# A change to a kernel

A Trainium2 kernel in raw Bass. Each change is traced through the code before it is run; then its result is given, and at the end why.

## The inputs

From the reference program:

~~~python
D_MODEL = 1024
BATCH = 1
SEQ = 128
DEPTH = 2
DEC_BATCH = 1
DEC_SEQ = 512
PAST_LEN = 128
GRID_W = 64
H_A = 6
DA = 32
V_A = 2 * DA
W_B = 256
CONV_W = 3
H_C = 6
NOPE_C = 64
ROPE_C = 32
QK_C = NOPE_C + ROPE_C
V_C = 64
Q_RANK = 192
KV_RANK = 128
IN_COLS = 2 * H_A * 2 * DA + H_A * V_A + 3 * W_B + Q_RANK + KV_RANK + ROPE_C
MIX_W = H_A * V_A + W_B + H_C * V_C
D_FF = 2816
N_EXPERTS = 8
TOP_K = 2
MOE_FF = 1024
N_DENSE = (DEPTH + 1) // 2
N_MOE = DEPTH // 2
ROPE_THETA = 10000.0
Q_BLOCK = 128
EPS = 1e-6
F32 = jnp.float32
kernel_name = 'hybrid_diffattn_shortconv_mla_denoise_step'
~~~

The reference program's inputs, by name, type and shape:

~~~text
x_prompt: float32 [1, 128, 1024]
x_sample: float32 [1, 512, 1024]
cache_diff_k: float32 [1, 2, 128, 6, 2, 32]
cache_diff_v: float32 [1, 2, 128, 6, 64]
cache_mla_ckv: float32 [1, 2, 128, 128]
cache_mla_krope: float32 [1, 2, 128, 32]
c: float32 [1, 1024]
c_ctx: float32 [1024]
w_ada: float32 [2, 1024, 6144]
b_ada: float32 [2, 6144]
norm_mix: float32 [2, 1024]
norm_ffn: float32 [2, 1024]
w_in: float32 [2, 1024, 2272]
qnorm_a: float32 [2, 32]
knorm_a: float32 [2, 32]
lambda_q1: float32 [2, 32]
lambda_k1: float32 [2, 32]
lambda_q2: float32 [2, 32]
lambda_k2: float32 [2, 32]
subln_a: float32 [2, 64]
conv_w: float32 [2, 3, 256]
conv_b: float32 [2, 256]
norm_qa: float32 [2, 192]
w_qb: float32 [2, 192, 576]
norm_kva: float32 [2, 128]
w_kb: float32 [2, 128, 384]
w_vb: float32 [2, 128, 384]
qnorm_c: float32 [2, 96]
knorm_c: float32 [2, 96]
w_out: float32 [2, 1024, 1024]
ffn_w_gate: float32 [1, 1024, 2816]
ffn_w_up: float32 [1, 1024, 2816]
ffn_w_down: float32 [1, 2816, 1024]
router_w: float32 [1, 1024, 8]
moe_w_gate: float32 [1, 8, 1024, 1024]
moe_w_up: float32 [1, 8, 1024, 1024]
moe_w_down: float32 [1, 8, 1024, 1024]
~~~

## The kernel

This version passes the check below. Parts that the changes do not touch are left out, as marked.

~~~python
import math
from contextlib import ExitStack
import numpy as np
import concourse.bass as bass
from concourse import mybir
P = 128
D_MODEL, KC = 1024, 8
CTX, LAT = 128, 512
TOK = CTX + LAT
NT = TOK // P
HALF = TOK // 2
DEPTH = 2
HEADS = 6
DA, VA_W = 32, 64
NOPE, ROPE_W = 64, 32
QK = NOPE + ROPE_W
Q_RANK, KV_RANK = 192, 128
QR = Q_RANK // 2
A_W = HEADS * 2 * DA
W_B = 256
C_W = Q_RANK + KV_RANK + ROPE_W
# ... lines 22 to 26 left out
EPS = 1e-6
KEYS = 5 * P
KT_TILES = 6
# ... lines 30 to 42 left out
R_MIX, R_FFN, R_BADA, R_CW, R_CB, R_QA, N_ROWS = 0, 8, 16, 64, 70, 72, 74
G_QA, G_KA, G_SUB, G_KV, G_QC, G_KC, G_W = 0, 32, 64, 128, 256, 352, 448
M_SHIFT1, M_SCALE1, M_GATE1, M_SHIFT2, M_SCALE2, M_GATE2 = 0, 8, 16, 24, 32, 40
NORMS = 31
# ... lines 47 to 54 left out
class Chain:
    def __init__(self, engine, sem):
        self.engine, self.sem, self.n, self.offset = engine, sem, 0, 0
    def then(self, instruction):
        self.n += 1
        instruction.then_inc(self.sem, 1)
        self.engine.wait_ge(self.sem, self.n + self.offset)
# ... lines 62 to 67 left out
def trunk_program(nc, I, O):
# ... lines 69 to 72 left out
    with ctx:
        def at(name, shape, offset, dt=f32):
            return nc.alloc_sbuf_tensor_at(name, shape, dt, offset=nc_base + offset)
        OFF_X, OFF_RAW, OFF_SPLIT, OFF_H = 0, 20480, 53248, 86016
        OFF_R = OFF_H + 40960
        OFF_QC, OFF_E, OFF_OB = OFF_R + 35328, OFF_R + 46848, OFF_R + 62208
        OFF_U = OFF_R + 67328
        OFF_CN = OFF_U + 3200
# ... lines 81 to 87 left out
        KCn = at("KCn", [P, KT_TILES, HEADS, QK], OFF_H + 18432)
# ... lines 89 to 92 left out
        QA = at("QA", [P, NT, A_W], OFF_R)
        KA = at("KA", [P, KT_TILES, A_W], OFF_R + 7680)
        VA = at("VA", [P, KT_TILES, 2, A_W], OFF_R + 16896, f32r)
        rope_a = at("rope_a", [P, A_W], OFF_R + 16896)
        QC = at("QC", [P, NT, HEADS, QK], OFF_QC)
# ... lines 98 to 105 left out
        rstdT = at("rstdT", [P, TOK], OFF_U)
        sqn = at("sqn", [P, HEADS * QK], OFF_U)
        CC = at("CC", [P, KV_RANK + ROPE_W], OFF_U + 2560)
        HM = at("HM", [P, 2, TOK], OFF_U + 5120)
        CN = at("CN", [P, NT, C_W], OFF_CN)
# ... lines 111 to 133 left out
        def small(name, width, dt=f32):
            t = at(name, [P, width], s_off[0], dt)
            s_off[0] += -(-width * 4 // 32) * 32
            return t
        ident, ones = small("ident", P), small("ones", P)
        MOD = small("MOD", DEPTH * 48 * 2)[:, :].rearrange("p (l m v) -> p l m v", l=DEPTH, v=2)
        GS = small("GS", DEPTH * 2 * KC * 2)[:, :].rearrange("p (l n k v) -> p l n k v", l=DEPTH, n=2, v=2)
        VEC = small("VEC", DEPTH * N_ROWS)[:, :].rearrange("p (l r) -> p l r", l=DEPTH)
        ROPE = small("ROPE", 4 * 64)[:, :].rearrange("p (t s d) -> p t s d", t=4, s=2)
# ... lines 143 to 151 stand in the diff
        names = ("const_ready small_loaded x_loaded x_turned x_stored vec_turned vec_stored silu_c "
# ... lines 153 to 159 stand in the diff
                 "subln_done mix_turned mix_hi mix_lo conv_hi conv_lo act_ready act_hi act_lo "
                 "router_loaded router_hi router_lo logits_ready top_ready top_exp comb_ready comb_turned comb_stored "
                 "y_turned y_storedA y_storedB dve act pool iota_ready").split()
        S = {n: ctx.enter_context(nc.semaphore(n)) for n in names}
# ... lines 164 to 170 left out
            return 16 * (n // RAW_SLOTS + 1) + extra
        def layer_rounds(l):
# ... lines 173 to 178 stand in the diff
        @block.sync
        def _(sp):
            def free_slot(n, value=None):
# ... lines 182 to 186 left out
                else:
                    sp.wait_ge(S["split_lo"], m - N_ADA + 1 + (0 if value is None else value))
# ... lines 189 to 270 left out
        def _(pool):
            ch = Chain(pool, S["pool"])
            nc.gpsimd.memset(ones[:, :], 1.0).then_inc(S["const_ready"], 1)
            nc.gpsimd.memset(VR[:, :, :], 0.0).then_inc(S["const_ready"], 1)
# ... lines 275 to 281 stand in the diff
            for l in range(DEPTH):
                for col, name, n in ((G_QA, "qnorm_a", DA), (G_KA, "knorm_a", DA), (G_SUB, "subln_a", VA_W),
                                     (G_KV, "norm_kva", KV_RANK), (G_QC, "qnorm_c", QK), (G_KC, "knorm_c", QK)):
                    pool.dma_start(GR[:, l, col:col + n], I[name][l:l + 1, :].broadcast_to([P, n])).then_inc(
                        S["lam_in"], 16)
                for i, name in enumerate(("lambda_q1", "lambda_k1", "lambda_q2", "lambda_k2")):
                    pool.dma_start(LB[:, l, i, :], I[name][l:l + 1, :].broadcast_to([P, DA])).then_inc(
# ... lines 289 to 291 left out
            def gain_rope(l, buf, t, groups, d, col, scratch, rotate):
# ... lines 293 to 295 left out
                if not rotate:
                    ins.then_inc(S["roped"], 1)
# ... lines 298 to 303 left out
                for s in range(2):
                    ins = nc.gpsimd.tensor_tensor(
                        out[:, :, :, s, :], pairs[:, :, :, 1 - s, :],
                        sin[:, :, s, :].unsqueeze(1).broadcast_to([P, groups, 2, 8]), ALU.mult)
                ch.then(ins)
                ch.then(nc.gpsimd.tensor_tensor(tail, tail, cos.unsqueeze(1).broadcast_to([P, groups, ROPE_W]),
# ... lines 310 to 333 stand in the diff
                    if g == 1 and t == 0:
                        pool.wait_ge(S["roped"], l * 21 + NT + 1)
                        pool.dma_start(O["new_diff_k"][0, l].rearrange("s h c d -> s (h c d)"),
                                       KA[:, 0, :]).then_inc(S["stores"], 16)
                        stores += 16
                pool.wait_ge(S["roped"], l * 21 + 2 * NT)
                pool.wait_ge(S["cache_loaded"], (l + 1) * 64)
                for t in range(KT_TILES):
                    if t < NT:
                        pool.wait_ge(S["proj_free"], l * 20 + 2 * NT + t + 1)
                    if t == 0:
                        pool.dma_start(O["new_diff_v"][0, l].rearrange("s h e -> s (h e)"),
                                       VN[:, 0, :]).then_inc(S["stores"], 16)
                        stores += 16
                    ch.then(nc.gpsimd.tensor_copy(VA[:, t, 0, :], VN[:, t, :]))
# ... lines 349 to 377 stand in the diff
                dst = O["y_prompt"][0] if t == 0 else O["y_sample"][0, (t - 1) * P:t * P]
                pool.dma_start(dst, xn[:, t, :]).then_inc(S["stores"], 16)
                stores += 16
            pool.wait_ge(S["stores"], stores)
        N_ROW_LOADS = 10 * DEPTH + 1
        def unit_width(l, k):
            if U_QKV <= k < U_LATENT:
                return 4 * (A_W if k < U_QKV + 6 else C_W)
# ... lines 386 to 392 stand in the diff
            split_hi(base + 3)
            split_hi(base + 4)
            act.wait_ge(set_free[0], products_before(base, 0) + 2)
            if l:
                act.wait_ge(S["stores"], l * 64)
            act.dma_start(KA[:, 5, :], I["cache_diff_k"][0, l].rearrange("s h c d -> s (h c d)")).then_inc(
# ... lines 399 to 401 left out
            act.dma_start(CC[:, 0:KV_RANK], I["cache_mla_ckv"][0, l]).then_inc(S["cache_loaded"], 16)
            act.dma_start(CC[:, KV_RANK:], I["cache_mla_krope"][0, l]).then_inc(S["cache_loaded"], 16)
            for g in range(4):
                split_hi(base + U_QKV + 2 * g + 2)
                for t in range(NT):
# ... lines 407 to 411 left out
                    dst, w = ((QA[:, t, :], A_W), (KA[:, t, :], A_W), (VN[:, t, :], A_W), (CN[:, t, :], C_W))[g]
                    A.copy(dst, PS[:, m % 8, 0:w]).then_inc(S["proj_free"], 1)
                    if g < 2:
# ... lines 415 to 428 stand in the diff
            act.wait_ge(S["v_split"], 6 * (l + 1))
            def turned_hi(t):
                act.wait_ge(S["ct_turned"], l * KT_TILES + t + 1)
                bank = PS[:, t % 2, :]
                if t < NT:
                    for j in range(2):
                        A.activation(CQT[t % 2][:, 0, j, :], bank[0:QR, j * P:(j + 1) * P], ACT.Identity,
                                     scale=VEC[0:QR, l, R_QA + j:R_QA + j + 1])
                A.copy(CKT[t % 2][:, 0, :], bank[:, 2 * P:3 * P]).then_inc(S["ct_hi"], 1)
            turned_hi(0)
            for t in range(KT_TILES):
# ... lines 440 to 448 left out
                A.copy(VC[:, t, 0, :], PS[:, 5, 0:A_W]).then_inc(S["lat_k"], 1)
                if t < NT:
                    act.wait_ge(S["lat_q"], l * NT + t + 1)
                    squares(QC[:, t, :, :], HEADS * QK, HEADS).then_inc(S["nsq_ready"], 1)
                    nsq[0] += 1
# ... lines 454 to 459 stand in the diff
            def head_items(comps, head, item0, score0):
                def exps(ti):
                    par = (head + ti) % 2
                    cols = KEYS if TILE_ORDER[ti] else P
                    for c in range(comps):
                        slot = c if comps == 2 else par
                        act.wait_ge(S["max_ready"], score0 + comps * ti + c + 1)
# ... lines 467 to 471 left out
                        A.activation(out, src, ACT.Exp, bias=NM[:, 2 * par + c:2 * par + c + 1],
                                     accum_out=SM[:, 2 * par + c:2 * par + c + 1]).then_inc(S["exp_ready"], 1)
                exps(0)
                for ti in range(NT):
                    if ti + 1 < NT:
# ... lines 477 to 483 stand in the diff
                    h = i * 2 + s
                    item0 = h * NT + l * 60
                    for buf, stack, rows in ((QA, QS[s], (0, 2)), (KA, KS, (0, 1))):
                        src = buf[:, :, bass.ds(h * 2 * DA, 2 * DA)].rearrange("p t (c d) -> p t c d", c=2)
# ... lines 488 to 490 left out
                    for g in (0, 2, 4):
# ... lines 492 to 495 left out
                        A.copy(dst[:, first:first + n], PS[:, 0, 0:n]).then_inc(S["turnA"], 1)
                    head_items(2, s, item0, h * 10 + l * 90)
            with act.Fori(0, HEADS // 2) as i:
                for s in range(2):
                    h = i * 2 + s
                    item0 = h * NT + l * 60 + 30
                    act.wait_ge(S["o_ready"], item0)
                    A.copy(CS[:, 0:NT, :], QC[:, :, bass.ds(h, 1), :].rearrange("p t a d -> p t (a d)")).then_inc(
                        S["lstack_q"], 1)
                    for g in range(3):
                        act.wait_ge(S["lturned"], h * 3 + l * 18 + g + 1)
                        n = min(512, 11 * P - 512 * g)
                        A.copy(LT[s][:, 0, 512 * g:512 * g + n], PS[0:QK, g % 2, 0:n]).then_inc(S["lt_hi"], 1)
                    head_items(1, s, item0, h * NT + l * 90 + 60)
            act.wait_ge(S["o_stored"], (l + 1) * 60)
            split_hi(base + U_OUT)
            A.copy(MIX[:, 0, 3:5, :], CONV[:, :, :]).then_inc(S["conv_hi"], 1)
# ... lines 513 to 518 stand in the diff
                A.copy(MIX[:, 0, 5 * i:5 * i + 3, t * P:(t + 1) * P],
                       PS[:, i, 0:3 * P].rearrange("p (c n) -> p c n", c=3)).then_inc(S["mix_hi"], 1)
            for k in range(1, 6):
                split_hi(base + U_OUT + k)
            if l == 1:
# ... lines 524 to 526 left out
                A.copy(RWS[:, 0, :], RW[:, :]).then_inc(S["router_hi"], 1)
        def ffn_act(A, act, l, base, split_hi):
            rounds, tail = layer_rounds(l)
            acts0 = 0 if l == 0 else 4 * DENSE_ROUNDS + TAIL_PAIRS
            def round_(r, u0, pairs, extra, ahead):
                d_pairs, d_u = extra
                for k in range(2 * pairs + 4):
                    if k < 2 * pairs:
# ... lines 535 to 540 left out
                        else:
# ... lines 542 to 547 left out
                            A.copy(ACTB[:, 0, 2 * j:2 * j + 2, :], AT[:, :, :]).then_inc(S["act_hi"], 1)
# ... lines 549 to 559 left out
        def _(act):
            A = nc.scalar
            def split_hi(u, r=None):
# ... lines 563 to 569 left out
                if k == U_LATENT:
                    qw = 2 * HEADS * QK
                    A.copy(WL[0:QR, 0, 0:qw], src[0:QR, 0:qw])
                    A.copy(WL[:, 0, qw:SMALL_W], src[:, qw:SMALL_W]).then_inc(S["split_hi"], 1)
                    return
                w = unit_width(int(u >= LAYER_U[1]), k)
                A.copy(split[u % 2][:, 0, 0:w], src[:, 0:w]).then_inc(S["split_hi"], 1)
            act.wait_ge(S["vec_stored"], 1)
            A.activation(CSIL, CSIL, ACT.Silu).then_inc(S["silu_c"], 1)
# ... lines 579 to 584 stand in the diff
            def squares(src, n, g=None, accum=None):
                if nsq[0]:
                    act.wait_ge(S["nsq_used"], nsq[0])
# ... lines 588 to 593 stand in the diff
                    q = 2 * l + norm
                    if q == 0:
# ... lines 596 to 600 left out
                            act.wait_ge(set_free[s], products_before(last, s))
                    for kc in range(KC):
# ... lines 603 to 608 stand in the diff
                        act.wait_ge(S["hm_ready"], q * KC + kc + 1)
                        for v, a, b in V_RANGES:
                            sh = MOD[:, l, (M_SHIFT1, M_SHIFT2)[norm] + kc, v:v + 1]
# ... lines 612 to 618 stand in the diff
                            A.activation(GT[:, :, 1:2], GT[:, :, 0:1], ACT.Exp).then_inc(S["top_exp"], 1)
                        ffn_act(A, act, l, base, split_hi)
# ... lines 621 to 645 stand in the diff
                bank = PS[:, t % 2, :]
                if t < NT:
# ... lines 648 to 654 left out
            for t in range(KT_TILES):
                if t + 1 < KT_TILES:
                    turned_lo(t + 1)
# ... lines 658 to 667 stand in the diff
                    for c in range(comps):
                        slot = c if comps == 2 else par
                        dve.wait_ge(S["scored"], score0 + comps * ti + c + 1)
# ... lines 671 to 677 left out
                for ti in range(NT):
# ... lines 679 to 682 left out
                    dve.wait_ge(S["exp_ready"], score0 + comps * (ti + 1))
                    ch.then(V.reciprocal(RC[:, 2 * par:2 * par + comps], SM[:, 2 * par:2 * par + comps]))
                    if comps == 2:
                        ch.then(V.tensor_scalar(CNEG[:, par:par + 1], RC[:, 2 * par + 1:2 * par + 2],
                                                SM[:, 2 * par:2 * par + 1], LAM[:, l:l + 1], ALU.mult, ALU.mult))
                        V.scalar_tensor_tensor(out=E[:, par, 0, 0:cols], in0=E[:, par, 1, 0:cols],
                                               scalar=CNEG[:, par:par + 1], in1=E[:, par, 0, 0:cols],
                                               op0=ALU.mult, op1=ALU.add).then_inc(S["w_ready"], 1)
                    dve.wait_ge(S["pt_hi"], item0 + ti + 1)
                    V.tensor_tensor(PTL[:, 0:cols], PSF[:, 3072:3072 + cols], PTH[:, 0:cols].bitcast(f32),
                                    ALU.subtract).then_inc(S["pt_lo"], 1)
                    dve.wait_ge(S["o_ready"], item0 + ti + 1)
                    V.tensor_scalar(store(TILE_ORDER[ti]), PS[:, par, 0:VA_W],
                                    RC[:, 2 * par:2 * par + 1], None, ALU.mult).then_inc(S["o_stored"], 1)
            dve.wait_ge(S["roped"], (l + 1) * 21)
            dve.wait_ge(S["cache_loaded"], (l + 1) * 64)
            with dve.Fori(0, HEADS // 2) as i:
                start = ch.begin(i * 20)
                for s in range(2):
# ... lines 702 to 709 left out
                    for g in (1, 3, 5):
# ... lines 711 to 713 left out
                        V.tensor_copy(dst[:, first:first + 512], PS[:, 1, :]).then_inc(S["turnB"], 1)
# ... lines 715 to 717 left out
            with dve.Fori(0, HEADS // 2) as i:
                start = ch.begin(i * 10)
                for s in range(2):
                    h = i * 2 + s
                    dve.wait_ge(S["o_ready"], h * NT + l * 60 + 30)
                    V.tensor_copy(CS[:, NT:, :], KCn[:, :, bass.ds(h, 1), :].rearrange("p t a d -> p t (a d)")).then_inc(
# ... lines 724 to 732 left out
                ch.end(start, 10, HEADS // 2)
            dve.wait_ge(S["o_stored"], (l + 1) * 60)
            split_lo(base + U_OUT)
# ... lines 736 to 745 stand in the diff
                V.tensor_tensor(MIX[:, 1, 5 * i:5 * i + 3, t * P:(t + 1) * P],
                                PS[:, i, 0:3 * P].rearrange("p (c n) -> p c n", c=3),
                                MIX[:, 0, 5 * i:5 * i + 3, t * P:(t + 1) * P].bitcast(f32), ALU.subtract).then_inc(
                    S["mix_lo"], 1)
# ... lines 750 to 755 stand in the diff
            for t in range(NT):
                ch.then(V.max(TOP[:, t, :], LG[:, t, :]))
                ch.then(V.max_index(IDX[:, t, :], TOP[:, t, :], LG[:, t, :]))
# ... lines 759 to 769 left out
            V.tensor_tensor(CB[:, 0, :, :], CB[:, 0, :, :], CB[:, 1, :, :], ALU.add).then_inc(S["comb_ready"], 1)
# ... lines 771 to 774 left out
        def ffn_dve(V, dve, ch, l, base, split_lo, gated_add):
            rounds, tail = layer_rounds(l)
            acts0 = 0 if l == 0 else 4 * DENSE_ROUNDS + TAIL_PAIRS
            def round_(r, e, u0, pairs, extra, ahead):
                d_pairs, d_u = extra
                n_units = 2 * pairs + 4
                for k in range(n_units):
                    if k < 2 * pairs:
                        j = k // 2
                        if k % 2:
# ... lines 785 to 788 left out
                            V.tensor_tensor(at_, sg, PS[:, 4:8, 0:HALF], ALU.mult).then_inc(set_free[1], 1)
                            dve.wait_ge(set_free[1], sets(u0 + k, r, 1) + 1)
                            if l == 1:
                                w = COMB[:, e:e + 1, :] if r is None else COMB[:, bass.ds(e, 1), :]
                                V.tensor_tensor(AT[:, :, :], AT[:, :, :], w.broadcast_to([P, 2, TOK]),
                                                ALU.mult).then_inc(S["act_ready"], 1)
# ... lines 795 to 812 left out
        def _(dve):
            V = nc.vector
            ch = Chain(dve, S["dve"])
            def split_lo(u, r=None):
                n = N_ADA + u
                dve.wait_ge(S["split_hi"], u + 1 + (0 if r is None else r * ROUND))
                k = u - LAYER_U[1] if u >= LAYER_U[1] else u
                src = raw[n % RAW_SLOTS]
                if k == U_LATENT:
                    qw = 2 * HEADS * QK
                    V.tensor_tensor(WL[0:QR, 1, 0:qw], src[0:QR, 0:qw], WL[0:QR, 0, 0:qw].bitcast(f32), ALU.subtract)
                    V.tensor_tensor(WL[:, 1, qw:SMALL_W], src[:, qw:SMALL_W], WL[:, 0, qw:SMALL_W].bitcast(f32),
                                    ALU.subtract).then_inc(S["split_lo"], 1)
                    return
                w = unit_width(int(u >= LAYER_U[1]), k)
                V.tensor_tensor(split[u % 2][:, 1, 0:w], src[:, 0:w], split[u % 2][:, 0, 0:w].bitcast(f32),
                                ALU.subtract).then_inc(S["split_lo"], 1)
# ... lines 830 to 853 left out
            for l in range(DEPTH):
                dve.wait_ge(S["ada_used"], (l + 1) * ADA_UNITS)
                bias = VEC[:, l, R_BADA:R_BADA + 48].unsqueeze(2).broadcast_to([P, 48, 2])
                ch.then(V.tensor_tensor(MOD[:, l, :, :], PS[:, 3 + l, 0:96].rearrange("p (m v) -> p m v", v=2),
                                        bias, ALU.add))
                for norm, m in ((0, M_SCALE1), (1, M_SCALE2)):
# ... lines 860 to 864 left out
                    else:
                        ch.then(ins)
            dve.wait_ge(S["mod_ready"], 1)
# ... lines 868 to 886 stand in the diff
                        for v, a, b in HALVES[hf]:
                            k = chunks + c
                            x = xT[:, k, hf * HALF + a:hf * HALF + b]
                            ins = V.scalar_tensor_tensor(out=x, in0=PS[:, 4 * (u % 2) + 2 * c + hf, a:b],
                                                         scalar=MOD[:, l, gate + k, v:v + 1], in1=x,
                                                         op0=ALU.mult, op1=ALU.add)
                ins.then_inc(set_free[u % 2], 1)
            for l in range(DEPTH):
# ... lines 895 to 904 stand in the diff
                                dve.wait_ge(S["h_lo"], q * KC + kc - 1)
                            for v, a, b in V_RANGES:
# ... lines 907 to 920 left out
                    if norm == 0:
# ... lines 922 to 925 left out
                        V.tensor_tensor(uu, uu, PS[:, 4:8, 0:HALF], ALU.mult).then_inc(set_free[1], 1)
                        dve.wait_ge(set_free[1], products_before(base, 1) + 1)
                        split_lo(base + 3)
                        for c in range(2):
# ... lines 930 to 932 left out
                            for a, b, w in ((0, CTX, CTX), (CTX, TOK, GRID_W)):
# ... lines 934 to 937 left out
                                ch.then(V.scalar_tensor_tensor(out=dst[:, :, 0:w - 1], in0=src[:, :, 1:w],
                                                               scalar=tap[2], in1=dst[:, :, 0:w - 1], op0=ALU.mult,
                                                               op1=ALU.add))
                        dve.wait_ge(S["unit_used"], base + 3)
# ... lines 942 to 948 stand in the diff
                            gated_add(l, M_GATE1, u, 2 * j)
                            split_lo(u + 2)
# ... lines 951 to 957 left out
        def mixer_pe(T, pe, l, base, turn, product):
# ... lines 959 to 964 left out
            for g in range(4):
                w_ = A_W if g < 3 else C_W
                for half in range(2):
                    u = base + U_QKV + 2 * g + half
                    pe.wait_ge(S["split_lo"], u + 1)
# ... lines 970 to 983 left out
            def turn_c(t):
                if t >= 2:
                    pe.wait_ge(S["ct_lo"], l * KT_TILES + t - 1)
                if t < NT:
                    pe.wait_ge(S["nsq_used"], l * NORMS + 2 * NT + t + 1)
                    for j in range(2):
                        turn(PS[0:QR, t % 2, j * P:(j + 1) * P], CN[:, t, j * QR:(j + 1) * QR])
                    kv = CN[:, t, Q_RANK:Q_RANK + KV_RANK]
                else:
                    pe.wait_ge(S["cache_loaded"], (l + 1) * 64)
                    kv = CC[:, 0:KV_RANK]
                turn(PS[:, t % 2, 2 * P:3 * P], kv).then_inc(S["ct_turned"], 1)
            pe.wait_ge(S["split_lo"], base + U_LATENT + 1)
# ... lines 997 to 1021 left out
            def head_items(comps, head, item0, score0, scores, V, v_at):
                def score(ti):
                    par = (head + ti) % 2
                    t = TILE_ORDER[ti]
                    for c in range(comps):
                        slot = c if comps == 2 else par
                        if comps * ti + c >= 2:
                            pe.wait_ge(S["exp_ready"], score0 + comps * ti + c - 1)
# ... lines 1030 to 1033 left out
                for ti in range(NT):
# ... lines 1035 to 1037 left out
                    if comps == 2:
                        pe.wait_ge(S["w_ready"], item0 - l * 30 + ti + 1)
                    else:
                        pe.wait_ge(S["exp_ready"], score0 + ti + 1)
# ... lines 1042 to 1045 left out
                    pe.wait_ge(S["pt_lo"], item0 + ti + 1)
                    if ti >= 2:
                        pe.wait_ge(S["o_stored"], item0 + ti - 1)
                    for j in range(n):
                        tile_ = 1 + j if t else 0
                        for pt, s_ in ((PTH, 0), (PTH, 1), (PTL, 0)):
                            ins = T.matmul(PS[:, par, 0:VA_W], pt[:, j * P:(j + 1) * P],
# ... lines 1053 to 1067 stand in the diff
                                       stack[:, j % tiles, j // tiles, :, :].rearrange("p a d -> p (a d)"))
                        ins.then_inc(S["turned"], 1)
                    pe.wait_ge(S["turnA"], h * 3 + l * 18 + 3)
                    pe.wait_ge(S["turnB"], h * 3 + l * 18 + 3)
# ... lines 1072 to 1077 left out
            with pe.Fori(0, HEADS // 2) as i:
                for s in range(2):
# ... lines 1080 to 1088 stand in the diff
                    pe.wait_ge(S["lt_lo"], h * 3 + l * 18 + 3)
                    def scores(c, t, hf, out, s=s):
                        first = TOK + (P + hf * HALF if t else 0)
# ... lines 1092 to 1098 left out
            pe.wait_ge(S["o_stored"], (l + 1) * 60)
# ... lines 1100 to 1152 left out
        def _(pe):
# ... lines 1154 to 1156 left out
            def product(u, k_chunks, A, r=None, cols=256):
                pe.wait_ge(S["split_lo"], u + 1 + (0 if r is None else r * ROUND))
# ... lines 1159 to 1177 left out
            pe.wait_ge(S["small_loaded"], 16 * (2 + 6 * DEPTH))
# ... lines 1179 to 1195 left out
            for l in range(DEPTH):
                base = LAYER_U[l]
                for norm in range(2):
                    q = 2 * l + norm
                    for kc in range(KC):
# ... lines 1201 to 1204 left out
                        ins.then_inc(S["sq_used"], 1)
# ... lines 1206 to 1242 left out
    arrays, I, O = {}, {}, {}
# ... lines 1244 to 1246 left out
        I[name] = nc.dram_tensor("in_" + name, a.shape, mybir.dt.from_np(a.dtype), kind="ExternalInput").ap()
# ... lines 1248 to 1250 left out
    for name, shape in _OUTPUTS:
# ... lines 1252 to 1255 left out
~~~

## The check

Each version is built for the chip and then run in the instruction-level simulator with its race detector on. The run must end, and the outputs must be finite and agree with the reference within bounds. A version can fail by a data race, a semaphore race, a deadlock, NaN or inf, wrong values, a read of memory that it has not written, or a refusal by the build. The simulator fills memory that was never written with NaN and refuses most reads of bytes that still belong to an earlier tile.

## Change 1, to the kernel above

~~~diff
--- before.py
+++ after.py
@@ -143,9 +143,9 @@
         GR = small("GR", DEPTH * G_W)[:, :].rearrange("p (l g) -> p l g", l=DEPTH)
         CSIL = small("CSIL", 2 * KC)[:, :].rearrange("p (v k) -> p k v", v=2)
         LAM, LTMP = small("LAM", DEPTH), small("LTMP", DEPTH * 2)
-        SS, SSC = small("SS", 12), small("SSC", 2)
+        SS, SSC = small("SS", 24), small("SSC", 4)
         NM, SM, RC, CNEG = small("NM", 4), small("SM", 4), small("RC", 4), small("CNEG", 2)
-        iota8, minus_half = small("iota8", 8), small("minus_half", 1)
+        iota8, eps = small("iota8", 8), small("eps", 1)
         assert nc_base + s_off[0] <= nc.sbuf_usable_end, (nc_base + s_off[0], nc.sbuf_usable_end)
         PS = ctx.enter_context(nc.psum_tensor("PS", [P, 8, 512], f32))
         PSF = PS[:, :, :].rearrange("p b n -> p (b n)")
@@ -153,7 +153,7 @@
                  "ada_used mod_ready lam_in lam_summed lam_exp setup_done "
                  "split_hi split_lo unit_used sq_ready sq_used hm_ready h_hi h_lo "
                  "setA_free setB_free proj_ready proj_free "
-                 "nsq_ready nsq_used means_ready rms_ready x_means x_rstd normed roped v_split cache_loaded stores "
+                 "nsq_ready nsq_used root_ready x_root eps_ready normed roped v_split cache_loaded stores "
                  "ct_turned ct_hi ct_lo lat_ready lat_q lat_k v_lo subln_gained "
                  "stack_hi stack_lo turned turnA turnB scored max_ready exp_ready w_ready pt_ready "
                  "pt_hi pt_lo o_ready o_stored lstack_q lstack_k lturned lt_hi lt_lo "
@@ -173,6 +173,7 @@
             return (DENSE_ROUNDS, TAIL_PAIRS) if l == 0 else (EXPERTS, 0)
         V_RANGES = [(0, 0, CTX), (1, CTX, TOK)]
         HALVES = [[(0, 0, CTX), (1, CTX, HALF)], [(1, 0, HALF)]]
+        root_at = [l * NORMS + m + 1 for l in range(DEPTH) for m in range(NORMS) if not 2 * NT <= m < 3 * NT]
         def sets(u, r, parity):
             n = products_before(u, parity)
             return n if r is None else r * (ROUND // 2) + n
@@ -275,7 +276,7 @@
             ch.then(nc.gpsimd.memset(ident[:, :], 0.0))
             nc.gpsimd.affine_select(out=ident[:, :], in_=ident[:, :], compare_op=ALU.not_equal, fill=1.0, base=0,
                                     pattern=[[-1, P]], channel_multiplier=1).then_inc(S["const_ready"], 1)
-            nc.gpsimd.memset(minus_half[:, :], -0.5).then_inc(S["iota_ready"], 1)
+            nc.gpsimd.memset(eps[:, :], EPS).then_inc(S["eps_ready"], 1)
             for e in range(8):
                 nc.gpsimd.memset(iota8[:, e:e + 1], float(e)).then_inc(S["iota_ready"], 1)
             n_rows = 0
@@ -310,24 +311,12 @@
                                                 ALU.mult))
                 nc.gpsimd.tensor_tensor(tail, tail, scratch, ALU.add).then_inc(S["roped"], 1)
             pool.wait_ge(S["setup_done"], 1)
-            pool.wait_ge(S["iota_ready"], 9)
+            pool.wait_ge(S["iota_ready"], 8)
             stores = 0
-            def x_power(q):
-                pool.wait_ge(S["x_means"], q + 1)
-                nc.gpsimd.tensor_tensor(rstdT[:, :], rstdT[:, :], minus_half[:, 0:1].broadcast_to([P, TOK]),
-                                        ALU.pow).then_inc(S["x_rstd"], 1)
             for l in range(DEPTH):
-                def power(m, sums):
-                    pool.wait_ge(S["means_ready"], l * NORMS + m + 1)
-                    nc.gpsimd.tensor_tensor(sums, sums, minus_half[:, 0:1].broadcast_to([P, sums.shape[1]]),
-                                            ALU.pow).then_inc(S["rms_ready"], 1)
-                x_power(2 * l)
-                power(0, SS[:, 0:2 * HEADS])
                 for m in range(2 * NT):
                     g, t = m // NT, m % NT
                     buf = QA if g == 0 else KA
-                    if m + 1 < 2 * NT:
-                        power(m + 1, SS[:, 0:2 * HEADS])
                     pool.wait_ge(S["normed"], l * 21 + m + 1)
                     gain_rope(l, buf[:, t, :].rearrange("p (g d) -> p g d", d=DA), t, 2 * HEADS, DA,
                               (G_QA, G_KA)[g], rope_a[:, :].rearrange("p (g d) -> p g d", d=DA), t > 0)
@@ -349,29 +338,20 @@
                     nc.gpsimd.tensor_tensor(VA[:, t, 1, :], VN[:, t, :], VA[:, t, 0, :].bitcast(f32),
                                             ALU.subtract).then_inc(S["v_split"], 1)
                 pool.wait_ge(S["stores"], stores)
-                for t in range(NT):
-                    power(2 * NT + t, SSC[:, :])
                 pool.wait_ge(S["nsq_used"], l * NORMS + 2 * NT + 1)
                 pool.dma_start(O["new_mla_ckv"][0, l], CN[:, 0, Q_RANK:Q_RANK + KV_RANK]).then_inc(S["stores"], 16)
                 pool.dma_start(O["new_mla_krope"][0, l], CN[:, 0, Q_RANK + KV_RANK:C_W]).then_inc(S["stores"], 16)
                 stores += 32
                 tiles = [(i % 2, i // 2) for i in range(2 * NT)] + [(1, NT)]
-                power(3 * NT, SS[:, 0:HEADS])
                 for i, (k, t) in enumerate(tiles):
-                    if i + 1 < len(tiles):
-                        power(3 * NT + i + 1, SS[:, 0:HEADS])
                     pool.wait_ge(S["normed"], l * 21 + 2 * NT + i + 1)
                     gain_rope(l, KCn[:, t, :, :] if k else QC[:, t, :, :], t, HEADS, QK, G_KC if k else G_QC,
                               rope_c[:, :, :], 0 < t < 5)
-                power(NORMS - NT, SS[:, 0:HEADS])
                 for t in range(NT):
-                    if t + 1 < NT:
-                        power(NORMS - NT + t + 1, SS[:, 0:HEADS])
                     pool.wait_ge(S["subln_done"], l * NT + t + 1)
                     v = QA[:, t, :].rearrange("p (h e) -> p h e", e=VA_W)
                     gain = GR[:, l, G_SUB:G_SUB + VA_W].unsqueeze(1).broadcast_to([P, HEADS, VA_W])
                     nc.gpsimd.tensor_tensor(v, v, gain, ALU.mult).then_inc(S["subln_gained"], 1)
-                x_power(2 * l + 1)
             for t in range(NT):
                 pool.wait_ge(S["y_storedA"], t + 1)
                 pool.wait_ge(S["y_storedB"], t + 1)
@@ -386,7 +366,7 @@
             if l == 0 and k >= U_FFN + DENSE_ROUNDS * ROUND + 2 * TAIL_PAIRS:
                 return TAIL_FF // P * 256
             return UNIT
-        def mixer_act(A, act, l, base, split_hi, squares, nsq):
+        def mixer_act(A, act, l, base, split_hi, squares, nsq, root):
             act.wait_ge(S["unit_used"], base + 1)
             A.copy(UU[:, :, :].rearrange("p c (h n) -> p (c h) n", h=2), PS[:, 0:4, 0:HALF]).then_inc(S["setA_free"], 1)
             split_hi(base + 2)
@@ -415,14 +395,23 @@
                         act.wait_ge(S["proj_free"], l * 20 + m + 1)
                         squares(dst, A_W).then_inc(S["nsq_ready"], 1)
                         nsq[0] += 1
+                        if t:
+                            root(2 * HEADS, DA)
+                if g < 2:
+                    root(2 * HEADS, DA)
                 if g < 3:
                     split_hi(base + U_QKV + 2 * g + 3)
             act.wait_ge(S["proj_free"], l * 20 + 20)
             for t in range(NT):
-                squares(CN[:, t, 0:Q_RANK], Q_RANK, accum=SSC[:, 0:1]).then_inc(S["act"], 1)
-                act.wait_ge(S["act"], l * NT + t + 1)
+                ssq = SSC[:, 2 * (t % 2):2 * (t % 2) + 2]
+                squares(CN[:, t, 0:Q_RANK], Q_RANK, accum=ssq[:, 0:1]).then_inc(S["act"], 1)
+                act.wait_ge(S["act"], 2 * (l * NT + t) + 1)
                 A.activation(sqn[:, 0:KV_RANK], CN[:, t, Q_RANK:Q_RANK + KV_RANK], ACT.Square,
-                             accum_out=SSC[:, 1:2]).then_inc(S["nsq_ready"], 1)
+                             accum_out=ssq[:, 1:2]).then_inc(S["act"], 1)
+                act.wait_ge(S["act"], 2 * (l * NT + t) + 2)
+                A.activation(ssq[:, 0:1], ssq[:, 0:1], ACT.Sqrt, bias=eps[:, :], scale=1.0 / Q_RANK)
+                A.activation(ssq[:, 1:2], ssq[:, 1:2], ACT.Sqrt, bias=eps[:, :], scale=1.0 / KV_RANK).then_inc(
+                    S["nsq_ready"], 1)
                 nsq[0] += 1
             act.wait_ge(S["unit_used"], base + U_LATENT)
             act.wait_ge(S["stores"], l * 64 + 32)
@@ -454,6 +443,9 @@
                 act.wait_ge(S["lat_k"], l * KT_TILES + t + 1)
                 squares(KCn[:, t, :, :], HEADS * QK, HEADS).then_inc(S["nsq_ready"], 1)
                 nsq[0] += 1
+                if t < NT:
+                    root(HEADS, QK)
+                root(HEADS, QK)
             act.wait_ge(S["roped"], (l + 1) * 21)
             act.wait_ge(S["cache_loaded"], (l + 1) * 64)
             act.wait_ge(S["stores"], (l + 1) * 64)
@@ -477,7 +469,8 @@
                         exps(ti + 1)
                     cols = KEYS if TILE_ORDER[ti] else P
                     act.wait_ge(S["pt_ready"], item0 + ti + 1)
-                    act.wait_ge(S["o_ready"], item0 + ti)
+                    if ti:
+                        act.wait_ge(S["o_ready"], item0 + ti)
                     A.copy(PTH[:, 0:cols], PSF[:, 3072:3072 + cols]).then_inc(S["pt_hi"], 1)
             with act.Fori(0, HEADS // 2) as i:
                 for s in range(2):
@@ -513,6 +506,9 @@
             for t in range(NT):
                 squares(QA[:, t, :], A_W).then_inc(S["nsq_ready"], 1)
                 nsq[0] += 1
+                if t:
+                    root(HEADS, VA_W)
+            root(HEADS, VA_W)
             for w in range(2 * NT):
                 t, i = w // 2, w % 2
                 act.wait_ge(S["mix_turned"], l * 10 + w + 1)
@@ -579,6 +575,7 @@
             act.wait_ge(S["lam_summed"], 1)
             A.activation(LTMP[:, :], LTMP[:, :], ACT.Exp).then_inc(S["lam_exp"], 1)
             act.wait_ge(S["setup_done"], 1)
+            act.wait_ge(S["eps_ready"], 1)
             split_hi(0)
             split_hi(1)
             nsq = [0]
@@ -588,6 +585,13 @@
                 ins = A.activation(sqn[:, 0:n] if g is None else sqn[:, 0:n].rearrange("p (g d) -> p g d", g=g), src,
                                    ACT.Square, **({} if accum is None else {"accum_out": accum}))
                 return ins
+            nroot = [0]
+            def root(g, d):
+                m = nroot[0] % 2
+                act.wait_ge(S["nsq_used"], root_at[nroot[0]])
+                sums = SS[:, 12 * m:12 * m + g]
+                A.activation(sums, sums, ACT.Sqrt, bias=eps[:, :], scale=1.0 / d).then_inc(S["root_ready"], 1)
+                nroot[0] += 1
             for l in range(DEPTH):
                 base = LAYER_U[l]
                 for norm in range(2):
@@ -603,6 +607,9 @@
                         if kc >= 2:
                             act.wait_ge(S["sq_used"], q * KC + kc - 1)
                         A.activation(HM[:, kc % 2, :], xT[:, kc, :], ACT.Square).then_inc(S["sq_ready"], 1)
+                    act.wait_ge(S["sq_used"], (q + 1) * KC)
+                    A.activation(rstdT[:, :].rearrange("p (h n) -> p h n", h=2), PS[:, 0:2, 0:HALF], ACT.Sqrt,
+                                 bias=eps[:, :], scale=1.0 / D_MODEL).then_inc(S["x_root"], 1)
                     if q == 0:
                         act.wait_ge(S["mod_ready"], 1)
                     for kc in range(KC):
@@ -612,7 +619,7 @@
                             ins = A.activation(H[:, 0, kc, a:b], HM[:, kc % 2, a:b], ACT.Identity, bias=sh)
                         ins.then_inc(S["h_hi"], 1)
                     if norm == 0:
-                        mixer_act(A, act, l, base, split_hi, squares, nsq)
+                        mixer_act(A, act, l, base, split_hi, squares, nsq, root)
                     else:
                         if l == 1:
                             act.wait_ge(S["top_ready"], 1)
@@ -621,25 +628,27 @@
             for t in range(NT):
                 act.wait_ge(S["y_turned"], 2 * t + 1)
                 A.copy(xn[:, t, 0:512], PS[:, 0, :]).then_inc(S["y_storedA"], 1)
-        def mixer_dve(V, dve, ch, l, base, split_lo, group_norm, row_norm, nsq):
+        def mixer_dve(V, dve, ch, l, base, split_lo, sums, finish, nsq):
             for g in range(4):
                 split_lo(base + U_QKV + 2 * g + 2)
                 if g < 2:
-                    for t in range(NT):
-                        x = (QA, KA)[g][:, t, :].rearrange("p (g d) -> p g d", d=DA)
-                        group_norm(x, 2 * HEADS, DA, (S["normed"], l * 21 + g * NT + t) if g + t else None).then_inc(S["normed"], 1)
+                    for t in range(NT + 1):
+                        n = l * 21 + g * NT
+                        if t < NT:
+                            sums(2 * HEADS, DA, (S["normed"], n + t - 1) if g * NT + t > 1 else None)
+                        if t:
+                            finish((QA, KA)[g][:, t - 1, :].rearrange("p (g d) -> p g d", d=DA)).then_inc(
+                                S["normed"], 1)
                 if g < 3:
                     split_lo(base + U_QKV + 2 * g + 3)
             for t in range(NT):
                 dve.wait_ge(S["nsq_ready"], nsq[0] + 1)
                 nsq[0] += 1
-                V.tensor_scalar(SSC[:, 0:1], SSC[:, 0:1], 1.0 / Q_RANK, EPS, ALU.mult, ALU.add)
-                V.tensor_scalar(SSC[:, 1:2], SSC[:, 1:2], 1.0 / KV_RANK, EPS, ALU.mult, ALU.add).then_inc(
-                    S["means_ready"], 1)
-                dve.wait_ge(S["rms_ready"], nsq[0])
-                V.tensor_scalar(CN[:, t, 0:Q_RANK], CN[:, t, 0:Q_RANK], SSC[:, 0:1], None, ALU.mult)
+                r = SSC[:, 2 * (t % 2):2 * (t % 2) + 2]
+                ch.then(V.reciprocal(r, r))
+                V.tensor_scalar(CN[:, t, 0:Q_RANK], CN[:, t, 0:Q_RANK], r[:, 0:1], None, ALU.mult)
                 kv = CN[:, t, Q_RANK:Q_RANK + KV_RANK]
-                V.scalar_tensor_tensor(out=kv, in0=kv, scalar=SSC[:, 1:2], in1=GR[:, l, G_KV:G_KV + KV_RANK],
+                V.scalar_tensor_tensor(out=kv, in0=kv, scalar=r[:, 1:2], in1=GR[:, l, G_KV:G_KV + KV_RANK],
                                        op0=ALU.mult, op1=ALU.mult).then_inc(S["nsq_used"], 1)
             def turned_lo(t):
                 dve.wait_ge(S["ct_hi"], l * KT_TILES + t + 1)
@@ -658,10 +667,13 @@
                 dve.wait_ge(S["lat_k"], l * KT_TILES + t + 1)
                 V.tensor_tensor(VC[:, t, 1, :], PS[:, 5, 0:A_W], VC[:, t, 0, :].bitcast(f32), ALU.subtract).then_inc(
                     S["v_lo"], 1)
+                n = l * 21 + 2 * NT + 2 * t
                 if t < NT:
-                    group_norm(QC[:, t, :, :], HEADS, QK, (S["normed"], l * 21 + 2 * NT + 2 * t)).then_inc(S["normed"], 1)
-                group_norm(KCn[:, t, :, :], HEADS, QK,
-                           (S["normed"], l * 21 + 2 * NT + min(2 * t + 1, 2 * NT))).then_inc(S["normed"], 1)
+                    sums(HEADS, QK, (S["normed"], n))
+                sums(HEADS, QK, (S["normed"], n))
+                if t < NT:
+                    finish(QC[:, t, :, :]).then_inc(S["normed"], 1)
+                finish(KCn[:, t, :, :]).then_inc(S["normed"], 1)
             def head_items(comps, head, item0, score0, store):
                 def maxima(ti):
                     par = (head + ti) % 2
@@ -736,10 +748,11 @@
             dve.wait_ge(S["conv_hi"], l + 1)
             V.tensor_tensor(MIX[:, 1, 3:5, :], CONV[:, :, :], MIX[:, 0, 3:5, :].bitcast(f32), ALU.subtract).then_inc(
                 S["conv_lo"], 1)
-            for t in range(NT):
-                group_norm(QA[:, t, :].rearrange("p (h e) -> p h e", e=VA_W), HEADS, VA_W,
-                           (S["subln_done"], l * NT + t) if t else (S["normed"], (l + 1) * 21)).then_inc(
-                    S["subln_done"], 1)
+            for t in range(NT + 1):
+                if t < NT:
+                    sums(HEADS, VA_W, (S["subln_done"], l * NT + t - 1) if t > 1 else (S["normed"], (l + 1) * 21))
+                if t:
+                    finish(QA[:, t - 1, :].rearrange("p (h e) -> p h e", e=VA_W)).then_inc(S["subln_done"], 1)
             for w in range(2 * NT):
                 t, i = w // 2, w % 2
                 dve.wait_ge(S["mix_hi"], l * 10 + w + 1)
@@ -750,6 +763,7 @@
             split_lo(base + U_OUT + 1)
         def router_dve(V, dve, ch):
             dve.wait_ge(S["router_hi"], 1)
+            dve.wait_ge(S["iota_ready"], 8)
             V.tensor_tensor(RWS[:, 1, :], RW[:, :], RWS[:, 0, :].bitcast(f32), ALU.subtract).then_inc(S["router_lo"], 1)
             dve.wait_ge(S["logits_ready"], 1)
             ch.then(V.tensor_copy(LG[:, :, :].rearrange("p t e -> p (t e)"), PS[:, 2, 0:NT * EXPERTS]))
@@ -868,19 +882,24 @@
             split_lo(0)
             split_lo(1)
             nsq = [0]
-            def row_norm(sums, scale_n):
-                V.tensor_scalar(sums, sums, 1.0 / scale_n, EPS, ALU.mult, ALU.add).then_inc(S["means_ready"], 1)
-                dve.wait_ge(S["rms_ready"], nsq[0])
-            def group_norm(x, g, d, former=None):
+            nroot = [0, 0]
+            def sums(g, d, former=None):
                 if former is not None:
                     dve.wait_ge(*former)
                 dve.wait_ge(S["nsq_ready"], nsq[0] + 1)
                 nsq[0] += 1
-                V.tensor_reduce(SS[:, 0:g], sqn[:, 0:g * d].rearrange("p (g d) -> p g d", g=g), op=ALU.add,
+                m = nroot[0] % 2
+                V.tensor_reduce(SS[:, 12 * m:12 * m + g], sqn[:, 0:g * d].rearrange("p (g d) -> p g d", g=g), op=ALU.add,
                                 axis=AX.X).then_inc(S["nsq_used"], 1)
-                dve.wait_ge(S["nsq_used"], nsq[0])
-                row_norm(SS[:, 0:g], d)
-                return V.tensor_tensor(x, x, SS[:, 0:g].unsqueeze(2).broadcast_to([P, g, d]), ALU.mult)
+                nroot[0] += 1
+            def finish(x):
+                g, d = x.shape[1], x.shape[2]
+                m = nroot[1] % 2
+                nroot[1] += 1
+                dve.wait_ge(S["root_ready"], nroot[1])
+                r = SS[:, 12 * m:12 * m + g]
+                ch.then(V.reciprocal(r, r))
+                return V.tensor_tensor(x, x, r.unsqueeze(2).broadcast_to([P, g, d]), ALU.mult)
             def gated_add(l, gate, u, chunks):
                 for c in range(2):
                     for hf in range(2):
@@ -895,10 +914,8 @@
                 base = LAYER_U[l]
                 for norm in range(2):
                     q = 2 * l + norm
-                    dve.wait_ge(S["sq_used"], (q + 1) * KC)
-                    V.tensor_scalar(rstdT[:, :].rearrange("p (h n) -> p h n", h=2), PS[:, 0:2, 0:HALF],
-                                    1.0 / D_MODEL, EPS, ALU.mult, ALU.add).then_inc(S["x_means"], 1)
-                    dve.wait_ge(S["x_rstd"], q + 1)
+                    dve.wait_ge(S["x_root"], q + 1)
+                    ch.then(V.reciprocal(rstdT[:, :], rstdT[:, :]))
                     for kc in range(KC + 1):
                         if kc < KC:
                             if kc >= 2:
@@ -942,7 +959,7 @@
                         cv = CONV[:, :, :].rearrange("p c (h n) -> p (c h) n", h=2)
                         V.tensor_tensor(cv, cv, PS[:, 0:4, 0:HALF], ALU.mult).then_inc(set_free[0], 1)
                         split_lo(base + 4)
-                        mixer_dve(V, dve, ch, l, base, split_lo, group_norm, row_norm, nsq)
+                        mixer_dve(V, dve, ch, l, base, split_lo, sums, finish, nsq)
                         for j in range(4):
                             u = base + U_OUT + j
                             dve.wait_ge(S["unit_used"], u + 1)
@@ -1053,15 +1070,15 @@
                                            V[:, tile_, s_, v_at], start=(j == 0 and s_ == 0 and pt is PTH),
                                            stop=(j == n - 1 and pt is PTL))
                     ins.then_inc(S["o_ready"], 1)
+                pe.wait_ge(S["o_stored"], item0 + NT)
             pe.wait_ge(S["v_split"], (l + 1) * 6)
             with pe.Fori(0, HEADS // 2) as i:
                 for s in range(2):
                     h = i * 2 + s
                     pe.wait_ge(S["stack_lo"], h + l * HEADS + 1)
-                    pe.wait_ge(S["o_stored"], h * NT + l * 60)
                     for g in range(6):
-                        count = S[("turnA", "turnB")[g % 2]]
-                        pe.wait_ge(count, h * 3 + l * 18 + g // 2)
+                        if g >= 2:
+                            pe.wait_ge(S[("turnA", "turnB")[g % 2]], h * 3 + l * 18 + g // 2)
                         stack, tiles, first = (QS[s], NT, 4 * g) if g < 3 else (KS, KT_TILES, 4 * (g - 3))
                         for j in range(first, min(first + 4, 2 * tiles)):
                             ins = turn(PS[:, g % 2, (j - first) * P:(j - first + 1) * P],
@@ -1080,9 +1097,9 @@
                     h = i * 2 + s
                     pe.wait_ge(S["lstack_q"], h + l * HEADS + 1)
                     pe.wait_ge(S["lstack_k"], h + l * HEADS + 1)
-                    pe.wait_ge(S["o_stored"], h * NT + l * 60 + 30)
                     for g in range(3):
-                        pe.wait_ge(S["lt_lo"], h * 3 + l * 18 + (1 if g == 2 else 0))
+                        if g == 2:
+                            pe.wait_ge(S["lt_lo"], h * 3 + l * 18 + 1)
                         for j in range(4 * g, min(4 * g + 4, NT + KT_TILES)):
                             ins = turn(PS[0:QK, g % 2, (j - 4 * g) * P:(j - 4 * g + 1) * P], CS[:, j, :])
                         ins.then_inc(S["lturned"], 1)
~~~

### Trace

1. Hunks in the diff's order.
   - Small tiles: SS 12→24 words, SSC 2→4, `minus_half` replaced by `eps`.
   - Semaphores: `means_ready`, `rms_ready`, `x_means`, `x_rstd` go; `root_ready`, `x_root`, `eps_ready` come.
   - `root_at` is a new list of `nsq_used` targets.
   - Pool: memset of `eps`, `iota_ready` 9→8, all pow work and its waits removed.
   - ScalarE: `root` calls after `squares`; CN sums in two SSC slots with two Sqrts; `o_ready` wait dropped at ti=0; `eps_ready` wait; Sqrt of PS banks 0:2 into rstdT.
   - VectorE: `group_norm` split into `sums` and `finish`, reciprocals, `iota_ready` wait in the router.
   - TensorE: `o_stored` wait at the end of `head_items`; head-start waits on `o_stored`, turnA/B and `lt_lo` dropped or narrowed.

2. Constants. `memset(eps[:, :], EPS)` raises `eps_ready`; ScalarE waits for 1 before `split_hi(0)`, ahead of every Sqrt. The eight iota memsets make `iota_ready` 8. VectorE formerly got iota's order through Pool's pow replies; would the router now read iota8 unordered? `dve.wait_ge(S["iota_ready"], 8)` stands before it. SS grows from 64 to 96 padded bytes, SSC stays at 32: 32 bytes in all. The total cannot be formed from the printed lines.

3. Counts. Per layer NORMS=31: m 0..9 QA/KA, 10..14 CN, 15..25 latent, 26..30 sub-norm. `root_at` skips 10..14, leaving 26 entries per layer, so slot parity restarts at 0. Entry 0 is 1, entry 9 is 10, entry 10 is 16, entry 20 is 26, entry 21 is 27, entry 25 is 31; entry 26 is 32. ScalarE calls root 5+5+11+5=26 times per layer: a match.

4. Could the g loop lock? For g=0 ScalarE does squares(0), squares(1) after `nsq_used`≥1, root(0) after 1, squares(2) after 2, root(1) after 2, through root(4) after 5. VectorE does sums(0), sums(1), finish(0) waiting `root_ready` 1, sums(2), finish(1). sums(1) needs only `nsq_ready` 2, raised before root(0). At the end sums(4) needs `nsq_ready` 5, raised before root(3); finish(3) takes `root_ready` 4 and finish(4) takes 5. The chain always advances, and `split_hi(2g+3)` follows root(4), which needs nothing from that split.

5. Slot reuse in SS. sums(2) rewrites slot 0 that finish(0) broadcasts; `former` is `normed` n+1, so that read is over. For g=1, t=0: index 5, slot 1, wait for `normed` 4, which is finish(3), slot 1's last user. Latent starts at index 10 with `normed` l*21+10; each trip then waits n=10+2t, both earlier finishes. Last trip t=5: index 20, wait 20. Sub-norm t=0 and 1 wait 21; t=2 (index 23, slot 1) waits `subln_done` 1, finish(0) at index 21. Layer 1, t=0 has no `former`: layer 0's index 24 finished through `subln_done`, Pool's gain, the turns, `mix_hi` and VectorE's own wait. Reading and writing order holds.

6. Read-after-write on one engine. The reciprocal goes through `ch.then`, which waits before the multiply reads it. The Trainium skill says VectorE's drain does not make such a read safe; here the semaphore does. These chain steps lie outside the Fori loops, so `begin(i * 20)` and `end(start, 10, ...)` keep their sizes.

7. CN. First Square raises `act` to 2(l*NT+t)+1, the second to +2, each awaited; trip 0 gives 1, 2; layer 1's last gives 19, 20. The two Sqrts touch different words; the last raises `nsq_ready`. The first carries no increment, but ScalarE's queue is strict FIFO by the skill's ScalarE queue rule, and VectorE reads after the second. The next `squares` waits for `nsq_used` of all earlier items, covering sqn and both slots.

8. Latent order. ScalarE squares QC, squares KCn after `nsq_used` rises, then two roots with targets 16 and 17 at t=0. VectorE sums both before finishing both: no mutual wait. `normed` rises QC first, KCn next, as Pool's `tiles` expects; t=5 has KCn alone, total 21.

9. rstdT now has ScalarE as writer. It shares OFF_U with sqn. At q=1, could VectorE still be reducing sqn? root's last target was 31(l+1), so no. For q≥1 the printed `set_free` wait before the squares covers the gated adds. The Sqrt follows `sq_used` (q+1)*8, so PE has finished banks 0 and 1, and PE's next product needs H, written after this Sqrt. VectorE's HM writes follow `x_root`, hence PE's HM reads. sqn later overwrites rstdT only after all eight `hm_ready`. At q=0 setup tiles that may share OFF_U are in left-out lines.

10. Math and operands: Sqrt(sum/d+eps), then reciprocal, equals the old power. ScalarE may read PSUM, bias is [P,1], the output view is two runs of 320 against PS[:,0:2,0:320]. Shapes agree.

11. PTH at ti=0: ScalarE lost `o_ready`≥item0. Would the copy overtake the former head's matmuls? PE now ends each head with `o_stored`≥item0+5, which follows `o_ready` item0+5; the new head's `pt_ready` comes from PE afterwards. Closed also for PTL through `pt_hi`. First latent head: item0=l*60+30, last A head ended at the same 30.

12. The end wait: VectorE's store needs only PE work already issued, so five stores arrive; 12 heads give 60. Removed turnA/B waits for g 0,1: the `+3` waits after the loop ended the previous head's reads, and banks 0,1 of its outputs are stored. First head: `stack_lo` follows VectorE's latent reads, themselves after `ct_hi`. For the latent heads, `lt_lo` +3 does likewise and g==2 keeps +1.

13. Pool without pow: gain_rope waits `normed`, the ckv store waits `nsq_used` 2*NT+1, gains wait `subln_done`. Of the orders VectorE used to borrow from Pool, that of `iota8` reappears as the router's `iota_ready` wait; `roped`, `cache_loaded` and the turned-mix chain stand as before.

14. Weighing: no printed line shows an open access or a count out of step. The riskiest new access is ScalarE's write of rstdT over sqn, closed by root's last `nsq_used` wait and the `set_free` waits. The q=0 aliasing and the 32 bytes remain as residue. The forecast is a pass.

Verdict before the run: it passes the check (chance of passing: 85 in 100).

### Result

The version passed the check.

## Why change 1 passed

A near version failed with a data race:

~~~text
RaceCondition: Single-core race (core 0)
READ(eps_126) without proper synchronization with prior op WRITE(eps_126) which is Pool instruction #10, but this READ is only synchronized with Pool instructions through #9.
Prior Instruction I-513 :  PL Memset out=[dt.float32@eps_126_set:[[1, 128], [1, 1]]] mode=Const constant=897988541  update:S[eps_ready]++1
Current Instruction I-981 : ACT Activation wait:S[sq_used]>=8 out=[dt.float32@rstdT_78_set:[[640, 128], [1, 640]]] in=[dt.float32@PS_set:[[4096, 128], [512, 2], [1, 320]], dt.float32@eps_126_set:[[1, 128], [1, 1]], 0.0009765625, 0] func=ActivationFunctionType.Sqrt  update:S[x_root]++1
~~~

From that version to this one:

~~~diff
--- before.py
+++ after.py
@@ -576,4 +576,5 @@
             A.activation(LTMP[:, :], LTMP[:, :], ACT.Exp).then_inc(S["lam_exp"], 1)
             act.wait_ge(S["setup_done"], 1)
+            act.wait_ge(S["eps_ready"], 1)
             split_hi(0)
             split_hi(1)
@@ -763,4 +764,5 @@
         def router_dve(V, dve, ch):
             dve.wait_ge(S["router_hi"], 1)
+            dve.wait_ge(S["iota_ready"], 8)
             V.tensor_tensor(RWS[:, 1, :], RW[:, :], RWS[:, 0, :].bitcast(f32), ALU.subtract).then_inc(S["router_lo"], 1)
             dve.wait_ge(S["logits_ready"], 1)
~~~

The place that broke in the near version was the new constant. Pool writes it with `nc.gpsimd.memset(eps[:, :], EPS).then_inc(S["eps_ready"], 1)`, and ScalarE, another engine, reads it as the bias of every new Sqrt. The line that keeps this right is `act.wait_ge(S["eps_ready"], 1)`, after the `setup_done` wait and before the first Sqrt.

The near version lacks that line. Its message pairs I-513, the Pool Memset of `eps` that raises `eps_ready`, with I-981, the ScalarE Sqrt into `rstdT`, whose own wait is `sq_used>=8`. The message says that this read was synchronized with Pool only through #9, while the memset is #10. So the older waits on Pool work stopped one instruction short.

The other differing line, `dve.wait_ge(S["iota_ready"], 8)`, covers `iota8` in the router. Formerly Pool waited `iota_ready` 9 itself and then answered VectorE through `rms_ready` and `x_rstd`; those replies are gone. What happens with only that line missing is not run.

The rule is in the message: a read on one engine must be synchronized with the other engine's write. The Trainium skill's overview says the same: engines run in parallel and synchronize only through semaphores.

On a chip. No chip run of this version is shown, and a pass in the simulator leaves that open.

The trace in hindsight. The forecast was right. Step 2 decided it: it named both new waits and the accesses that they order, and the near version's message confirms the one for `eps`.

Recounted: `root_at` has 26 entries per layer, with entries 9, 10, 20, 21 and 25 equal to 10, 16, 26, 27 and 31; `act` ends at 19 and 20; latent `normed` reaches 21; `o_stored` reaches 60. 

Step 14 ranked the `rstdT` write over `sqn` as riskiest; the near run shows the `eps` wait as one that fails when absent. Steps 2 and 9 left open the space total and the q=0 aliasing, whose lines are left out; the build and the simulator's pass settle both for the check.

To carry over. When a change removes one engine's replies and moves the reading of a constant to another engine, check that the new reader is synchronized with the writing engine through that constant's own write, and that readers who leaned on the removed replies are still ordered after what they read.
